# A change to a kernel

A Trainium2 kernel in Tile. Each change is traced through the code before it is run; then its result is given, and at the end why.

## The inputs

From the reference program:

~~~python
D_MODEL = 1024
BATCH = 1
SEQ = 512
DEPTH = 1
PLE_DIM = 256
CONV_WIDTH = 1024
CONV_K = 3
N_HEADS = 4
QK_DIM = 1024
V_DIM = 2048
DK = QK_DIM // N_HEADS
DV = V_DIM // N_HEADS
CHUNK = 64
EPS = 1e-6
SPLIT_SIZES = (CONV_WIDTH, CONV_WIDTH, CONV_WIDTH, CONV_WIDTH,
               QK_DIM, QK_DIM, V_DIM, V_DIM, V_DIM, N_HEADS, N_HEADS,
               D_MODEL, D_MODEL)
N_IN = sum(SPLIT_SIZES)
SPLIT_POINTS = tuple(int(s) for s in np.cumsum(SPLIT_SIZES)[:-1])
kernel_name = "hybrid_shortconv_mlstm_gated_merge"
_drawn_inputs = setup_inputs
def setup_inputs(seed: int = 0) -> dict:
    key = jax.random.key(seed)
    ks = jax.random.split(key, 16)
    nrm = jax.random.normal
    f32 = jnp.float32
    x = nrm(ks[0], (BATCH, SEQ, D_MODEL), f32)
    p = nrm(ks[1], (DEPTH, BATCH, SEQ, PLE_DIM), f32)
    g_mix = 1.0 + 0.02 * nrm(ks[2], (DEPTH, D_MODEL), f32)
    w_in = nrm(ks[3], (DEPTH, D_MODEL, N_IN), f32) * D_MODEL ** -0.5
    conv_w = nrm(ks[4], (DEPTH, CONV_K, CONV_WIDTH), f32) * CONV_K ** -0.5
    conv_b = 0.02 * nrm(ks[5], (DEPTH, CONV_WIDTH), f32)
    w_a_out = nrm(ks[6], (DEPTH, CONV_WIDTH, D_MODEL), f32) * CONV_WIDTH ** -0.5
    gb_noise = 0.1 * nrm(ks[7], (DEPTH, 2 * N_HEADS), f32)
    f_offset = jnp.concatenate([jnp.zeros((N_HEADS,), f32), jnp.linspace(3.0, 6.0, N_HEADS, dtype=f32)])
    b_gates = gb_noise + f_offset
    g_head = 1.0 + 0.02 * nrm(ks[8], (DEPTH, V_DIM), f32)
    w_b_out = nrm(ks[9], (DEPTH, V_DIM, D_MODEL), f32) * V_DIM ** -0.5
    w_o = nrm(ks[10], (DEPTH, D_MODEL, D_MODEL), f32) * D_MODEL ** -0.5
    g_ple = 1.0 + 0.02 * nrm(ks[11], (DEPTH, D_MODEL), f32)
    w_ple_gate = nrm(ks[12], (DEPTH, D_MODEL, D_MODEL), f32) * D_MODEL ** -0.5
    w_ple = nrm(ks[13], (DEPTH, PLE_DIM, D_MODEL), f32) * PLE_DIM ** -0.5
    g_final = 1.0 + 0.02 * nrm(ks[14], (D_MODEL,), f32)
    return {"x": x, "p": p, "g_mix": g_mix, "w_in": w_in, "conv_w": conv_w,
            "conv_b": conv_b, "w_a_out": w_a_out, "b_gates": b_gates,
            "g_head": g_head, "w_b_out": w_b_out, "w_o": w_o, "g_ple": g_ple,
            "w_ple_gate": w_ple_gate, "w_ple": w_ple, "g_final": g_final}
def setup_inputs(seed=0):
    import zlib
    import numpy as np
    out = dict(_drawn_inputs(seed))
    spreads = {}
    factors = {'g_mix': 4.185,
     'conv_b': 44.696,
     'g_head': 64.0,
     'g_ple': 64.0,
     'g_final': 8.251,
     'p': 8.0,
     'w_ple_gate': 8.0,
     'w_ple': 8.0}
    for name, (base, spread) in spreads.items():
        noise = np.random.default_rng([zlib.crc32(name.encode()), seed]).standard_normal(out[name].shape)
        drawn = base * np.exp(spread * noise) if base else spread * noise
        out[name] = __import__('jax').numpy.asarray(drawn.astype(out[name].dtype))
    for name, factor in factors.items():
        out[name] = (out[name] * factor).astype(out[name].dtype)
    return out
~~~

## The kernel

This version passes the check below. Parts that the changes do not touch are left out, as marked.

~~~python
from collections import deque
from contextlib import ExitStack
import concourse.bass as bass
import concourse.tile as tile
from concourse import mybir
from concourse.masks import make_identity
from concourse._compat import with_exitstack
F32 = mybir.dt.float32
F32R = mybir.dt.float32r
AF = mybir.ActivationFunctionType
ALU = mybir.AluOpType
P = 128
S = 512
NT = S // P
D = 1024
KT = D // P
PLE = 256
NH = 4
DK = 256
DV = 512
EPS = 1e-6
NEG = -1e30
LOW = 2.0 ** -32
XA, BA, CA, ZA = 0, 1024, 2048, 3072
Q, K, V, O, ZB = 4096, 5120, 6144, 8192, 10240
IG, GA, GB = 12288, 12296, 13320
HC = 4
HH = HC // 2
CW = 512
NRAW = 4
@with_exitstack
def hybrid_block(ctx, tc, x, p, g_mix, w_in, conv_w, conv_b, w_a_out, b_gates, g_head,
# ... lines 33 to 35 left out
    ET = mybir.EngineType
    ctx.enter_context(tc.manual_schedule(engines={ET.PE, ET.Activation, ET.DVE, ET.Pool}))
    const = ctx.enter_context(tc.tile_pool(name="const", bufs=1))
    wraw = ctx.enter_context(tc.tile_pool(name="wraw", bufs=NRAW))
    wsplit = ctx.enter_context(tc.tile_pool(name="wsplit", bufs=2))
    ps_mm = ctx.enter_context(tc.tile_pool(name="ps_mm", bufs=4, space=bass.MemoryType.PSUM))
    ps_x = ctx.enter_context(tc.tile_pool(name="ps_x", bufs=4, space=bass.MemoryType.PSUM))
    dram = ctx.enter_context(tc.tile_pool(name="dram", bufs=1, space=bass.MemoryType.DRAM))
    def open_pool(name, bufs=1, **kw):
        c = tc.tile_pool(name=name, bufs=bufs, reuse_waits="tile", **kw)
        return c, c.__enter__()
    def close(*cs):
        for c in cs:
            c.__exit__(None, None, None)
# ... lines 50 to 56 left out
    H2 = S // 2
    def chunk(view, k0, pieces):
        got, pos = [], 0
        for c, n in pieces:
            got.append((view[:, k0:k0 + HC, c:c + n], slice(0, HC), slice(pos, pos + n)))
            pos += n
        chunks.append(got)
        return len(chunks) - 1
    def block(view, pieces, halves=(0, HC)):
        for k0 in halves:
            operands.append((chunk(view, k0, pieces), []))
    def pair(view, p1, p2, on_dve=0):
        where = ((p1, 0), (p1, HC), (p2, HC), (p2, 0)) if on_dve == 2 else ((p1, 0), (p1, HC), (p2, 0), (p2, HC))
        b11, b21, b12, b22 = (chunk(view, k, p) for p, k in where)
        if on_dve == 2:
            b12, b22 = b22, b12
        e2, e3 = (dve if on_dve >= n else None for n in (2, 1))
        t3 = [(b12, b22, e3)]
        operands.extend([(b11, [(b11, b12, None)]), (b21, [] if e3 else t3), (b11, [(b11, b22, e2)]),
                         (b22, t3 if e3 else []), (b11, [(b11, b21, e2)]), (b12, []), (b11, [])])
# ... lines 77 to 111 left out
    for i, (r, add) in enumerate(operands):
        last_use[r] = i
        for to, c, eng in add:
# ... lines 115 to 119 left out
    def load_raw(between=None):
        i = state["raw"]
        state["raw"] += 1
        raws[i] = spare[i] if i in spare else wraw.tile([P, HC, CW], F32, name=f"wraw{i}", tag="wraw")
        for src, ks, cs in chunks[i]:
            nc.sync.dma_start(raws[i][:, ks, cs], src)
            if between:
                between = between()
        if i in begun:
            active.append(begin_sum(i))
    def add_chunk(to, c, ks):
        for src, _, cs in chunks[c]:
            nc.gpsimd.dma_start(raws[to][:, ks, cs], src[:, ks, :], accum_op=ALU.add)
    def begin_sum(i):
        yield
        yield
        for h in range(2):
            add_chunk(i, begun[i], slice(HH * h, HH * h + HH))
    def load_free():
        while state["raw"] < len(chunks):
            i = state["raw"]
            if (spare[i] is None) if i in spare else (sum(c not in spare for c in raws) >= NRAW):
                break
            load_raw()
    def split_tiles(i, h):
        parts = [wsplit.tile([P, HH, CW], F32R, name=f"w{u}{i}{h}", tag=f"w{u}{h}", align_bytes=256)
                 for u in ("hi", "lo")]
        splits.setdefault(i, []).append(parts)
        return raws[operands[i][0]][:, HH * h:HH * h + HH, :], *parts
    def split_half(i, h, e_lo=None):
        t, hi, lo = split_tiles(i, h)
        act.activation(hi, t, AF.Copy)
        (e_lo or dve).tensor_tensor(lo, t, hi.bitcast(F32), ALU.subtract)
        ks = slice(HH * h, HH * h + HH)
        for to, c, eng in operands[i][1]:
            if eng is not None:
                eng.tensor_tensor(raws[to][:, ks, :], raws[to][:, ks, :], raws[c][:, ks, :], ALU.add)
            else:
                add_chunk(to, c, ks)
        if h == 1:
            done(i)
    def done(i):
        for c in [c for c in raws if last_use[c] == i]:
            del raws[c]
        load_free()
    def queue_split():
        i = state["split"]
        if i < len(operands):
            state["split"] = i + 1
            pieces.extend((i, h) for h in range(2))
    def next_operand(follow=True):
        i = state["use"]
        state["use"] += 1
        while pieces:
            split_half(*pieces.popleft())
        if follow:
            queue_split()
        got = splits.pop(i)
        return [[got[kt // HH][u][:, kt % HH, :] for kt in range(HC)] for u in range(2)]
    def tick():
        new = [g for g in fresh if not next(g, True)]
        fresh.clear()
        if pieces:
            split_half(*pieces.popleft())
        active[:] = [g for g in active if not next(g, True)] + new
    def step(*some):
        tick()
        fresh.extend(g for g in some if g is not None)
    def drain():
        while active or fresh:
            tick()
    def mm3(ps, a, b, first, last, **kw):
        pe.matmul(ps, lhsT=a[0], rhs=b[0], start=first, stop=False, **kw)
        pe.matmul(ps, lhsT=a[0], rhs=b[1], start=False, stop=False, **kw)
        pe.matmul(ps, lhsT=a[1], rhs=b[0], start=False, stop=last, **kw)
    def cut(hi, lo, src, scale=None):
        if scale is None:
            act.activation(hi, src, AF.Copy)
            dve.tensor_tensor(lo, src, hi.bitcast(F32), ALU.subtract)
        else:
            act.activation(hi, src, AF.Copy, scale=scale)
            dve.scalar_tensor_tensor(lo, src, scale, hi.bitcast(F32), ALU.mult, ALU.subtract)
    def newton(e, a, r):
        dve.tensor_tensor(e, a, r, ALU.mult)
        dve.tensor_tensor(e, e, r, ALU.mult)
        dve.tensor_scalar(e, e, -0.5, 1.5, ALU.mult, ALU.add)
    ident = const.tile([P, P], F32, name="ident")
    make_identity(nc, ident)
    cmask = const.tile([P, P], F32, name="cmask")
# ... lines 209 to 211 left out
    mhalf = const.tile([P, NT], F32, name="mhalf")
    pool.memset(mhalf, -0.5)
    ones = const.tile([P, 1], F32, name="ones")
    dve.memset(ones, 1.0)
    c158 = const.tile([P, 1], F32, name="c158")
    dve.memset(c158, 1.875)
    ple_d = dram.tile([P, NT, D], F32, name="ple_d")
    mx_d = dram.tile([NH, S], F32, name="mx_d")
    yt_d = [dram.tile([P, 2, HC, H2], F32, name=f"yt_d{h}") for h in range(NH)]
    qk_d = {h: dram.tile([P, 4, S], F32, name=f"qk_d{h}") for h in (1, 3)}
    sg_d = [dram.tile([P, NT, CW], F32, name=f"sg_d{g}") for g in range(4)]
    z_d = {h: dram.tile([P, NT, DV], F32, name=f"z_d{h}") for h in (1, 3)}
    hn_ctx, hnp = open_pool("hn", side="right")
    hn_hi = hnp.tile([P, KT, S], F32R, name="hn_hi", align_bytes=256)
    hn_lo = hnp.tile([P, KT, S], F32R, name="hn_lo", align_bytes=256)
    hn = (hn_hi, hn_lo)
    hs_ctx, hsp = open_pool("hs", side="right")
    hs = {i: [hsp.tile([P, HC, H2], F32R, name=f"hs{i}{u}", align_bytes=256) for u in range(2)] for i in (1, 0, 3, 2)}
    tp_ctx, tp = open_pool("temps")
    def temp(tag, name=None, dt=F32):
        return tp.tile([P, S], dt, name=name or tag, tag=tag, bufs={"c": 3}.get(tag, 2))
    order = ["ma", "mb"]
    def bank(m, tag=None):
        return ps_mm.tile([P, S], F32, name="mm", tag=tag or order[m // 2], bufs=2)
    def block_fm(post=None):
        pss = [None] * 4
        for c in range(2):
            w = next_operand()
            for m in range(4):
                if c == 0:
                    pss[m] = bank(m)
                for kt in range(HC):
                    mm3(pss[m], [u[kt][:, m * P:(m + 1) * P] for u in w], [u[:, c * HC + kt, :] for u in hn],
                        c == 0 and kt == 0, c == 1 and kt == HC - 1)
                step(post(m, pss[m]) if c == 1 else None)
    def strassen(lhs, sink, fm=False, groups=1, place=None, at_once=False):
        acc, bb, cc, sn, sv = ([None, None] for _ in range(5))
        def product(j, banks, tag, task):
            for g in range(groups):
                w = next_operand()
                x = lhs[j * groups + g]
                for i in range(2):
                    if tag and g == 0:
                        banks[i] = bank(i, tag)
                    for f in (range(2) if fm else (0,)):
                        for kt in range(HC):
                            if fm:
                                f0 = (2 * i + f) * P
                                o, a, b = banks[i][:, f * H2:(f + 1) * H2], [u[kt][:, f0:f0 + P] for u in w], [u[:, kt, :] for u in x]
                            else:
                                o, a, b = banks[i], [u[:, kt, i * P:(i + 1) * P] for u in x], [u[kt] for u in w]
# ... lines 263 to 265 left out
        def snap(to, i, tag, src, scale):
            to[i] = temp(tag)
            act.activation(to[i], src, AF.Copy, scale=scale)
        def out(u, v, op, n, t):
            c = place(n, t) if place else temp("c")
            dve.tensor_tensor(c, u, v, op)
            return c
        def t1(i):
            snap(sn, i, "s", acc[i], 1.0)
            yield
        def t2(i):
            c = out(sn[i], bb[i], ALU.add, 0, i)
            yield
            yield from sink(0, i, c)
        def t3(i):
            snap(sv, i, "v", cc[i], 1.0)
            yield
        def t5(i):
            snap(sn, i, "s", acc[i], -1.0)
            c = out(sn[i], cc[i], ALU.subtract, 1, i)
            yield
            yield from sink(1, i, c)
        def t6(i):
            snap(sn, i, "s", acc[i], -1.0)
            c = out(sn[i], sv[i], ALU.subtract, 1, 2 + i)
            if not at_once:
                yield
            yield from sink(1, 2 + i, c)
# ... lines 294 to 302 left out
    def sink_conv(c, zb, ya, last):
# ... lines 304 to 307 left out
        def turned():
            pts = [ps_x.tile([P, S], F32, name="ptu", tag="x") for _ in range(2)]
            for f in range(2):
                for t in range(NT):
                    pe.transpose(pts[f][:, t * P:(t + 1) * P], um[:, t, f * P:(f + 1) * P], ident)
            return pts
        def taps(f, pt):
            for j in (1, 0):
                to = v[:, f, 2 - j:]
                dve.scalar_tensor_tensor(to, pt[:, :S - 2 + j], w[f][j], to, ALU.mult, ALU.add)
        def gated(f):
            dve.tensor_tensor(v[:, f, :], v[:, f, :], g[:, f, :], ALU.mult)
        def high(f):
            act.activation(ya[0][:, c + f, :], v[:, f, :], AF.Copy)
        def rest(f):
            dve.tensor_tensor(ya[1][:, c + f, :], v[:, f, :], ya[0][:, c + f, :].bitcast(F32), ALU.subtract)
        def move(i, on_dve, of=blocks, to=g):
            k, q = divmod(i, P // B)
            src = of[k * B:(k + 1) * B].rearrange("p t (f q a) -> p t f q a", q=P // B, a=B)[:, :, :, q]
            dst = to[q * B:(q + 1) * B].rearrange("p f (t b a) -> p t f b a", t=NT, a=B)[:, :, :, k]
            if on_dve:
                dve.tensor_copy(dst, src)
            else:
                act.activation(dst, src, AF.Copy)
        def first_tap(f, pt):
            act.activation(v[:, f, :], pt, AF.Identity, scale=w[f][2], bias=b[f])
        def after():
            yield
            late = not ya
            if late:
                ya.extend(hp.tile([P, KT, S], F32R, name=f"ya{i}", tag=t, align_bytes=256) for i, t in enumerate(("qk", "vv")))
# ... lines 339 to 341 left out
            else:
                plan = ((2, []), (2, [0]), (2, [1]), (3, []), (3, []), (4, []))
            pts = turned()
            todo = deque(range((P // B) ** 2))
            for i, (n, firsts) in enumerate(plan):
                for f in firsts:
                    first_tap(f, pts[f])
                if i in (4, 5):
                    taps(i - 4, pts[i - 4])
                for _ in range(n):
                    move(todo.popleft(), False)
                yield
            assert not todo
            for some in (gated, high):
                for f in range(2):
                    some(f)
# ... lines 358 to 361 left out
        def after_last():
            yield
            bu = zb[:, :, :H2]
            for t in range(0, NT, 2):
                dve.transpose(bu[:, t:t + 2, :], um[:, t:t + 2, :])
# ... lines 367 to 376 left out
            for f in range(2):
                taps(f, ut[:, f, :])
            for some in (gated, high, rest):
                for f in range(2):
                    some(f)
                yield
        def product_of(t, x, y):
            dve.tensor_tensor(um[:, t, :], x, y, ALU.mult)
            if t == NT - 1:
                active.append(after_last() if last else after())
            yield
        def sink(n, t, src):
            if n == 0:
                if t < 2:
                    dve.tensor_tensor(um[:, t, :], src[:, :H2], src[:, H2:], ALU.mult)
                    return
                x = temp("c", "cx")[:, :H2]
                act.activation(x, src[:, :H2], AF.Copy)
                active.append(product_of(t, x, src[:, H2:]))
                yield
            elif t % 2:
                bs, zs = (zb[:, t - 1:t + 1, i * H2:(i + 1) * H2] for i in range(2))
                z = temp("e", "cz").rearrange("p (t f) -> p t f", t=2)
                act.activation(z, zs, AF.Sigmoid)
                dve.tensor_tensor(bs, bs, zs, ALU.mult)
# ... lines 402 to 405 left out
        return sink
    start_ctx, sp = open_pool("start")
    pin = sp.tile([P, NT, PLE], F32, name="pin", tag="hsf0", align_bytes=256)
    p_v = p[0, 0].rearrange("(t p) c -> p t c", p=P)
    state["raw"] = 1
    raws[0] = wraw.tile([P, HC, CW], F32, name="wraw0", tag="wraw")
    def load_ple(q, queue=nc.sync):
        src, ks, cs = chunks[0][q]
        queue.dma_start(raws[0][:, ks, cs], src)
    for i, queue in enumerate((nc.sync, nc.scalar)):
        queue.dma_start(pin[:, 2 * i:2 * i + 2, :], p_v[:, 2 * i:2 * i + 2, :])
    for q in range(2):
        load_ple(q)
    warm, *ptp = (ps_x.tile([P, S], F32, name="ptp", tag="x") for _ in range(3))
    zeros = [nc.const_aps.tensor(0.0, [P, n], F32).bitcast(F32R) for n in (P, S)]
    for _ in range(8):
        pe.matmul(warm, lhsT=zeros[0], rhs=zeros[1], start=True, stop=True)
    pT = [sp.tile([P, 2, S], F32R, name=f"pT{i}", tag="pT" if i else "hsf1", align_bytes=256) for i in range(2)]
    wg = sp.tile([P, KT, P], F32R, name="wg", align_bytes=256)
    prow = sp.tile([64, P], F32, name="prow")
    wg_raw = sp.tile([P, KT, 2 * NH], F32, name="wg_raw")
    bg = sp.tile([NH, 2], F32, name="bg")
    ss = sp.tile([P, NT], F32, name="ss")
    tmp = [sp.tile([P, NT], F32, name=f"rtmp{i}") for i in range(3)]
    ples = [temp(u, f"ple{i}") for i, u in enumerate("cccessvv")]
    xin = sp.tile([P, NT, D], F32, name="xin", tag="xin")
    hnf = sp.tile([P, KT, S], F32, name="hnf")
    sq = hnf[:, 0:2, :].rearrange("p k s -> p (k s)")
    x_v = x[0].rearrange("(t p) d -> p t d", p=P)
    for t in range(NT):
        nc.sync.dma_start(xin[:, t, :], x_v[:, t, :])
        if t % 2:
            load_ple(2 + t // 2)
    pool.memset(wg.bitcast(F32), 0.0)
    nc.sync.dma_start(prow[0:8, :], g_mix[0].rearrange("(c p) -> c p", p=P))
    nc.sync.dma_start(prow[8:32, :], conv_w[0].rearrange("j (c p) -> (j c) p", p=P))
    nc.sync.dma_start(prow[32:40, :], conv_b[0].rearrange("(c p) -> c p", p=P))
    nc.sync.dma_start(prow[40:56, :], g_head[0].rearrange("(c p) -> c p", p=P))
    nc.sync.dma_start(prow[56:64, :], g_ple[0].rearrange("(c p) -> c p", p=P))
    load_raw()
    nc.sync.dma_start(wg_raw, w_in_v[:, :, IG:IG + 2 * NH])
    nc.sync.dma_start(bg, b_gates[0].rearrange("(g h) -> h g", g=2))
    prm = const.tile([P, 64], F32, name="prm")
    gm = prm[:, 0:8]
    cw = prm[:, 8:32]
    cb = prm[:, 32:40]
    gh = prm[:, 40:56]
    gp = prm[:, 56:64]
    def turn_p(k):
        for t in range(NT):
            pe.transpose(ptp[k][:, t * P:(t + 1) * P], pin[:, t, k * P:(k + 1) * P], ident)
    def square_x(t):
        act.activation(sq, xin[:, t, :], AF.Square, accum_out=ss[:, t:t + 1])
    def power_x(t):
        dve.tensor_scalar(tmp[0][:, t:t + 1], ss[:, t:t + 1], 1.0 / D, EPS, ALU.mult, ALU.add)
        pool.tensor_tensor(tmp[1][:, t:t + 1], tmp[0][:, t:t + 1], mhalf[:, :1], ALU.pow)
    def newton_x(t):
        a, r, e = (u[:, t:t + 1] for u in tmp)
        dve.scalar_tensor_tensor(e, r, a, r, ALU.mult, ALU.mult)
        dve.tensor_scalar(e, e, -0.5, 1.5, ALU.mult, ALU.add)
    def scale_x(t, cs):
        dve.tensor_scalar(xin[:, t, cs], xin[:, t, cs], *(u[:, t:t + 1] for u in tmp[1:]), ALU.mult, ALU.mult)
    def turn_x(k, ts=range(NT), pt=None):
        if pt is None:
            pt = ps_x.tile([P, S], F32, name="pt", tag="x")
        for t in ts:
            pe.transpose(pt[:, t * P:(t + 1) * P], xin[:, t, k * P:(k + 1) * P], ident)
        return pt
    def cut_x(k, pt):
        cut(hn_hi[:, k, :], hn_lo[:, k, :], pt, gm[:, k:k + 1])
    def join_x(k):
        dve.tensor_tensor(hnf[:, k:k + 2, :], hn_hi[:, k:k + 2, :].bitcast(F32), hn_lo[:, k:k + 2, :].bitcast(F32), ALU.add)
    def keep_ple(t, n, on_dve=False):
        u, ps = ples[4 * n + t], pss[n, t]
        if on_dve:
            dve.tensor_copy(u, ps)
        else:
            act.activation(u, ps, AF.Copy)
    for h in range(2):
        split_tiles(0, h)
    def quarter(q):
        hi, lo = (u[:, q % HH, :] for u in splits[0][q // HH])
        return hi, lo, raws[0][:, q, :]
    def high(q):
        hi, _, raw = quarters[q]
        act.activation(hi, raw, AF.Copy)
    def low(hi, lo, src):
        dve.tensor_tensor(lo, src, hi.bitcast(F32), ALU.subtract)
    quarters = [quarter(q) for q in range(4)]
    whi, wlo = ([u[i] for u in quarters] for i in range(2))
    splits.pop(0)
    state["split"] = 2
    state["use"] = 1
    del raws[0]
    pss = {(0, t): bank(t) for t in range(NT)}
    PART = [(0, 0), (1, 0), (0, 1)]
    def ple_pass(n, k, i, ts=range(NT)):
        u, v = PART[i]
        for t in ts:
            pe.matmul(pss[n, t], lhsT=pT[u][:, k, t * P:(t + 1) * P], rhs=(whi, wlo)[v][2 * n + k],
                      start=(k, i) == (0, 0), stop=(k, i) == (1, 2))
    first, second = (0, 1), (2, 3)
    turn_p(0)
    dve.tensor_copy(pT[0][:, 0, :], ptp[0])
    high(0)
    low(pT[0][:, 0, :], pT[1][:, 0, :], ptp[0])
    low(*quarters[0])
    turn_p(1)
    high(1)
    low(*quarters[1])
    cut(pT[0][:, 1, :], pT[1][:, 1, :], ptp[1])
    for t in first:
        square_x(t)
    for i in range(3):
        ple_pass(0, 0, i)
    for t in range(NT):
        for i in range(3):
            ple_pass(0, 1, i, (t,))
    whole, front, back = slice(0, D), slice(0, CW), slice(CW, D)
    power_x(0)
    keep_ple(0, 0, True)
    high(2)
    newton_x(0)
    power_x(1)
    scale_x(0, whole)
    keep_ple(1, 0)
    keep_ple(2, 0)
    low(*quarters[2])
    newton_x(1)
    for cs in (front, back):
        scale_x(1, cs)
    for t in second:
        square_x(t)
    power_x(2)
    dve.tensor_copy(whi[3], quarters[3][2])
    power_x(3)
    keep_ple(3, 0)
    for t in second:
        newton_x(t)
        scale_x(t, front)
    pss.update({(1, t): ps_x.tile([P, S], F32, name="mmp", tag="x") for t in range(NT)})
    for i in range(3):
        ple_pass(1, 0, i)
    pts = [turn_x(k, first, bank(k)) for k in range(HC - 1)]
    pe.transpose(pts[2][:, H2:H2 + 64], prow, ident[:64, :64])
    for i in range(2):
        ple_pass(1, 1, i)
    pts.append(turn_x(HC - 1, first, bank(HC - 1)))
    dve.tensor_copy(prm, pts[2][:, H2:H2 + 64])
    low(*quarters[3])
    split_half(1, 0)
    for k in range(HC):
        turn_x(k, second, pts[k])
    ple_pass(1, 1, 2)
    for k in range(HC):
        if k == HC - 1:
            keep_ple(0, 1)
        cut_x(k, pts[k])
        if k == 1:
            for t in second:
                scale_x(t, back)
    for t in range(1, NT):
        keep_ple(t, 1)
    split_half(1, 1, pool)
    for g in range(2):
        src = wg_raw[:, :, g * NH:(g + 1) * NH]
        dve.tensor_copy(wg[:, :, 32 * g:32 * g + NH], src)
        dve.tensor_tensor(wg[:, :, 64 + 32 * g:64 + 32 * g + NH], src,
                          wg[:, :, 32 * g:32 * g + NH].bitcast(F32), ALU.subtract)
    for n in range(2):
        for t in range(NT):
            nc.sync.dma_start(ple_d[:, t, n * CW:(n + 1) * CW], ples[4 * n + t])
    load_free()
    pss = [bank(m) for m in range(4)]
    state["use"] = 2
    state["split"] = 3
    w = splits.pop(1)
    for h in range(2):
        for m in range(4):
            for kt in range(HH):
                mm3(pss[m], [u[:, kt, m * P:(m + 1) * P] for u in w[h]], [u[:, h * HH + kt, :] for u in hn],
                    h == 0 and kt == 0, False)
            if HC * h + m in range(1, HC + 1):
                k = HC * h + m + HC - 1
                cut_x(k, turn_x(k))
            if h and m % 2:
                split_half(2, m // 2)
            if m % 2:
                join_x(HC * h + m - 1)
    def left():
        a11, a12 = (hnf[:, c * HC:(c + 1) * HC, :H2] for c in range(2))
        a21, a22 = (hnf[:, c * HC:(c + 1) * HC, H2:] for c in range(2))
        hsf = [sp.tile([P, HC, H2], F32, name=f"hsf{i}", tag=f"hsf{i}", align_bytes=256) for i in range(2)]
        yield
# ... lines 600 to 604 left out
        yield
        low = None
        for i, src, scale in ((0, hsf[0], 1.0), (3, a12, 1.0), (1, hsf[1], -1.0), (2, a21, 1.0)):
            act.activation(hs[i][0], src, AF.Copy, scale=scale)
            if low:
                dve.scalar_tensor_tensor(*low)
            low = (hs[i][1], src, scale, hs[i][0].bitcast(F32), ALU.mult, ALU.subtract)
            yield
        dve.scalar_tensor_tensor(*low)
    hq = [[u[:, c * HC:(c + 1) * HC, v * H2:(v + 1) * H2] for u in hn] for c, v in ((0, 0), (1, 0), (1, 1))]
    hn_lhs = [hq[0], hq[1], hs[0], hs[3], hs[1], hs[2], hq[2]]
    def keep_qk(m, ps, wait=None):
        u = temp("eevv"[m], "qk_s")
        act.activation(u, ps, AF.Copy)
        if wait is None:
            nc.gpsimd.dma_start(qk_d[1][:, m, :], u)
        else:
            wait.append(u)
        yield
    B = nc.vector.STREAM_SQUARE_SIZE
    rows32 = sp.tile([B, 8, S], F32, name="rows", tag="xin")
    rows = rows32[:NH]
    turned = sp.tile([B, 14, P], F32, name="turned")
    li, lf, la, u1, off, bcf, ul0f, mxf = (rows[:, i, :] for i in range(8))
    bc, ul0, mx, lfv = (u.rearrange("h (t l) -> h t l", l=P) for u in (bcf, ul0f, mxf, lf))
    PAIR = {(j, t): t * (t + 1) // 2 + j for t in range(NT) for j in range(t + 1)}
    ul = rows[:, 2:5, :].rearrange("h a b -> h (a b)").rearrange("h (n s) -> h n s", s=P)
    mrow = lf
    carry = const.tile([NH, NT], F32, name="carry")
# ... lines 634 to 677 left out
    colsb = const.tile([P, 56], F32, name="colsb")
    enm = const.tile([P, NT, NH], F32, name="enm")
    cols = const.tile([P, 8, NT], F32, name="cols")
    w = next_operand()
    psg = ps_x.tile([P, S], F32, name="psg", tag="x")
    for k in range(KT):
        pe.matmul(psg, lhsT=wg[:, k, :], rhs=hn_hi[:, k, :], start=k == 0, stop=False)
        pe.matmul(psg, lhsT=wg[:, k, :], rhs=hn_lo[:, k, :], start=False, stop=k == KT - 1)
    active.append(gate_rows())
    active.append(left())
# ... lines 688 to 692 left out
    def sink_gate(g):
        def sink(n, t, src):
            sg = temp("e", "sg") if n == 0 and t > 1 else src
            act.activation(sg, src, AF.Sigmoid)
            nc.gpsimd.dma_start(sg_d[g + n][:, t, :], sg)
            yield
        return sink
# ... lines 700 to 703 left out
    POFF = [0, 512, 896, 1152]
    T0 = [0, 128, 256, 384]
    def ptile(u, j, t):
        a = POFF[j] + (t - j) * P
        return u[:, a:a + P]
    def turning(h, half, place=None):
        both = hp.tile([P, 2, NT, DV], F32, name="yc", tag="vv", align_bytes=256)
# ... lines 711 to 718 left out
        def turn(y, t):
            dve.transpose(blocks[:, t % n, :], y[:, t, :])
        def move(i, on_dve):
            b, q = divmod(i, P // B)
            src = blocks[b * B:(b + 1) * B].rearrange("p t (v q a) -> p t v q a", q=P // B, a=B)[:, :, :, q]
            dst = spread[q * B:(q + 1) * B].rearrange("p v (t b a) -> p t v b a", t=n, a=B)[:, :, :, b]
            if on_dve:
                dve.tensor_copy(dst, src)
            else:
                act.activation(dst, src, AF.Copy)
        def put(i, queue=nc.gpsimd):
            queue.dma_start(yt_d[h][:, i], spread if half else spread[:, :, i * H2:(i + 1) * H2])
        return turn, move, put, spare
    def moves(move, plan):
        todo = deque(range((P // B) ** 2))
        for n_act, n_dve in plan:
            for i in range(max(n_act, n_dve)):
                if i < n_act:
                    move(todo.popleft(), False)
                if i < n_dve:
                    move(todo.popleft(), True)
            yield
        assert not todo
# ... lines 742 to 761 left out
    def qk_tile():
        both = hp.tile([P, 2, 4, S], F32R, name="qk", tag="qk", align_bytes=256)
        return [both[:, i] for i in range(2)]
    def recut(h, raw, qk):
        for _ in range(7):
            yield
        for m in range(4):
            nc.sync.dma_start(raw[:, m, :], qk_d[h][:, m, :])
        for _ in range(5):
            yield
        qk.extend(qk_tile())
        for m in range(4):
            cut(qk[0][:, m, :], qk[1][:, m, :], raw[:, m, :])
            if m < 3:
                yield
    den, dabs, inv, hss, hr, *htmp = (cols[:, i, :] for i in range(8))
    mxbs = []
    def load_maxima(h):
        mxbs.append(hq2.tile([P, S], F32, name="mxb"))
        nc.scalar.dma_start(mxbs[0], mx_d[h].partition_broadcast(P))
    def scores(h, qk, pr, pp, done):
# ... lines 783 to 792 left out
        mxd = hq2.tile([P, NT, P], F32, name="mxd")
# ... lines 794 to 798 left out
        for k in range(NT + 3):
            if k < NT:
                t0 = min(T0[k], 256)
                sc[k] = ps_x.tile([P, S], F32, name="sc", tag="x")
# ... lines 803 to 838 left out
    def head(h, qk):
        vv = []
        def sink_qk(n, t, src):
            fs, ps = slice(2 * (t % 2), 2 * (t % 2) + 2), slice(t // 2 * H2, (t // 2 + 1) * H2)
            src = src.rearrange("p (f s) -> p f s", f=2)
            if n == 1:
                nc.gpsimd.dma_start(qk_d[h + 1][:, fs, ps], src)
                return
            for _ in range(4 if t < 2 else 0):
                yield
            if not qk:
                qk.extend(qk_tile())
            cut(*[u[:, fs, ps] for u in qk], src)
            yield
        if h == 2:
            strassen(hn_lhs, sink_qk, True)
        pr = [hq2.tile([P, 1280], F32R, name=f"pr{i}", align_bytes=256) for i in range(2)]
        pp = hq2.tile([P, 1280], F32, name="pp")
        gt = []
        def sink_vo(n, t, src):
            if n == 0:
                for _ in range(2 if t < 2 and h else 0):
                    yield
                if not vv:
                    both = hp.tile([P, 2, NT, DV], F32R, name="vv", tag="vv", align_bytes=256)
# ... lines 864 to 875 left out
        def scored():
            both = hp.tile([P, 2, NT, DV], F32, name="gty", tag="qk", align_bytes=256)
            gt.extend(both[:, i] for i in range(2))
            if h % 2:
                nc.gpsimd.dma_start(gt[0], z_d[h])
# ... lines 881 to 883 left out
        def weighted_sum(t, ps):
            dve.tensor_scalar(y[:, t, :], ps, inv[:, t:t + 1], None, ALU.mult)
            junk = temp("e", "junk")
            act.activation(junk, y[:, t, :], AF.Square, accum_out=hss[:, t:t + 1])
            if (h, t) == (NH - 1, NT - 1):
                yield from rsqrt()
            yield
        for t in range(NT):
            ps = ps_x.tile([P, S], F32, name="pv", tag="x")
# ... lines 893 to 895 left out
        def norm(t):
            dve.scalar_tensor_tensor(y[:, t, :], y[:, t, :], hr[:, t:t + 1], gt[:, t, :], ALU.mult, ALU.mult)
        def rsqrt():
            a, r, e = htmp
            dve.tensor_scalar(a, hss, 1.0 / DV, EPS, ALU.mult, ALU.add)
            pool.tensor_tensor(r, a, mhalf, ALU.pow)
            yield
            newton(e, a, r)
            dve.tensor_tensor(hr, r, e, ALU.mult)
            for t in range(NT) if h % 2 else ():
                norm(t)
                if t == 1:
                    yield
# ... lines 909 to 948 left out
    m = mp.tile([P, NT, D], F32, name="m", tag="m")
    cv_ctx, cvp = open_pool("conv")
    zb = cvp.tile([P, NT, S], F32, name="zb")
# ... lines 952 to 956 left out
    yf = {h: (wbp if h == 3 else yfp).tile([P, 2, HC, H2], F32, name=f"yf{h}", tag=f"yf{h}", align_bytes=256) for h in (0, 2, 1, 3)}
    for h in (0, 2, 1, 3):
        nc.gpsimd.dma_start(yf[h], yt_d[h])
    hsf = wbp.tile([P, 2, HC, H2], F32, name="yhs", tag="yhs", align_bytes=256)
    hsf = [hsf[:, g] for g in range(2)]
    units = {}
    def left_high(k):
        j, g = divmod(k, 2)
        a11, a21, a12, a22 = (yf[2 * g + r][:, v] for r, v in ((0, 0), (0, 1), (1, 0), (1, 1)))
        src = (a11, a12, hsf[g], a12, a11, a21, a22)[j]
        both = wbp.tile([P, 2, HC, H2], F32R, name=f"l{k}", tag=f"ring{k % 3}", align_bytes=256)
        units[k] = [both[:, u] for u in range(2)]
        scale = -1.0 if j == 4 else 1.0
        act.activation(units[k][0], src, AF.Copy, scale=scale)
        return lambda: dve.scalar_tensor_tensor(both[:, 1], src, scale, both[:, 0].bitcast(F32), ALU.mult, ALU.subtract)
    def scale_head(h):
        for v in range(HC):
            act.activation(yf[h][:, :, v, :], yf[h][:, :, v, :], AF.Copy, scale=gh[:, HC * h + v:HC * h + v + 1])
# ... lines 975 to 998 left out
    def first_quarter(i):
        if i == 12:
            first.append(sgp.tile([P, 2, CW], F32, name="mblocks", align_bytes=256))
        if i in (13, 14):
            dve.transpose(first[0][:, i - 13, :], m[:, i - 13, :CW])
        for b, q in (divmod(j, P // B) for j in range(*{18: (0, 4), 20: (4, 9), 21: (9, 16)}.get(i, (0, 0)))):
            src = first[0][b * B:(b + 1) * B].rearrange("p t (v q a) -> p t v q a", q=P // B, a=B)[:, :, :, q]
            dst = f22[q * B:(q + 1) * B].rearrange("p v (t b a) -> p t v b a", t=2, a=B)[:, :, :, b]
            act.activation(dst, src, AF.Copy)
    first = []
    def left_heads():
        yield
        for k in range(3, 14):
# ... lines 1012 to 1018 left out
            if k == 5:
                spare[place_b12] = wbp.tile([P, HC, CW], F32, name="wraws", tag="yhs", align_bytes=256)
# ... lines 1021 to 1026 left out
    def load_gate(to):
        if todo:
            n, t = todo.popleft()
            nc.gpsimd.dma_start(to, sg_d[n][:, t, :])
            sgb.append(to)
    def gate_conv(n):
        sga = [temp(u, "sga") for u in ("ssvv", "sscc")[n]]
        for t in range(NT):
            nc.sync.dma_start(sga[t], sg_d[2 + n][:, t, :])
        def post(t, ps):
            dve.tensor_tensor(m[:, t, n * CW:(n + 1) * CW], sga[t], ps, ALU.mult)
            yield
        return post
    active.append(left_first())
    pss = {(n, t): ps_x.tile([P, S], F32, name="mma", tag="x") if n else bank(t) for n in range(2) for t in range(NT)}
    post = [gate_conv(0)]
    for c in range(2):
# ... lines 1044 to 1059 left out
        if c == 0:
            close(cv_ctx)
            sg_ctx, sgp = open_pool("gates")
            for i in range(4):
                load_gate(temp("e", "sgb") if i > 1 else sgp.tile([P, S], F32, name=f"sgx{i}"))
    la = hp.tile([P, 2, 2, HC, H2], F32R, name="la", tag="qk", align_bytes=256)
    xr = hp.tile([P, NT, D], F32, name="xr", tag="vv", align_bytes=256)
    xs = [xr[:, (t + 2) % NT, :] for t in range(NT)]
# ... lines 1068 to 1072 left out
    def quarter_turned(h, n):
        pts = [ps_x.tile([P, S], F32, name="pth", tag="x") for _ in range(2)]
        for i in range(HC):
            for t in range(2):
                k = n * HC + i
                pe.transpose(pts[i // 2][:, (i % 2) * H2 + t * P:(i % 2) * H2 + (t + 1) * P],
                             m[:, 2 * h + t, k * P:(k + 1) * P], ident)
        return [(slice(2 * i, 2 * i + 2), pts[i].rearrange("p (f s) -> p f s", f=2)) for i in range(2)]
    def cut_quarter(to, q):
        for ks, pt in q:
            cut(*[u[:, ks, :] for u in to], pt)
    made = []
    def keep_quarter(to, q):
        for ks, pt in q:
            act.activation(to[:, ks, :], pt, AF.Copy)
    def lefts_1():
        assert len(made) == 14 or max(made) >= 11
        q = quarter_turned(0, 1)
        yield
        keep_quarter(f21, q)
        yield
        yield
        dve.tensor_tensor(f1, f22, f21, ALU.subtract)
        yield
        yield
        cut(*o_s1, f1)
    def lefts_2():
        q = quarter_turned(1, 1)
        yield
        cut_quarter(o_a11, q)
        yield
        for ks, pt in q:
            f11.append((ks, temp("c", "f11")))
            act.activation(f11[-1][1].rearrange("p (f s) -> p f s", f=2), pt, AF.Copy)
    def lefts_3():
# ... lines 1108 to 1124 left out
        u = yfp.tile([P, 2, HC, H2], F32R, name="lc", tag="yf2", align_bytes=256)
# ... lines 1126 to 1131 left out
    def sink_heads(n, t, src):
        sg = sgb.popleft()
        mc = m[:, t, n * CW:(n + 1) * CW]
        dve.tensor_tensor(sg, sg, src, ALU.mult)
        dve.tensor_tensor(mc, mc, sg, ALU.add)
        yield
        if n == 1 and t % 2:
            active.append((lefts_1, lefts_2)[t // 2]())
        yield
        load_gate(sg)
    def load_x():
        for i, t in enumerate((2, 3, 0, 1)):
            if i % 2 == 0:
                yield
            for n in range(2):
                nc.scalar.dma_start(xs[t][:, n * CW:(n + 1) * CW], x[0, t * P:(t + 1) * P, n * CW:(n + 1) * CW])
# ... lines 1148 to 1153 left out
    ls = wop.tile([P, 2, 2, HC, H2], F32R, name="ls", tag="ls", align_bytes=256)
    o_s4, o_s3 = ([ls[:, i, v] for v in range(2)] for i in range(2))
    lb = ep.tile([P, 2, 2, HC, H2], F32R, name="lb", tag="lb", align_bytes=256)
    o_s2, o_a12 = ([lb[:, i, v] for v in range(2)] for i in range(2))
    gfin = ep.tile([P, D], F32, name="gfin")
    ess = ep.tile([P, NT, 2], F32, name="ess")
    etot = ep.tile([P, NT], F32, name="etot")
    er = ep.tile([P, NT], F32, name="er")
    etmp = [ep.tile([P, NT], F32, name=f"etmp{i}") for i in range(3)]
    half = [slice(0, CW), slice(CW, D)]
    ple = {}
    def load_ends():
        u = wop.tile([P, NT, D], F32, name="ple", tag="ls", align_bytes=256)
        for t in (2, 3, 0, 1):
            nc.sync.dma_start(u[:, t, :], ple_d[:, t, :])
            ple[t] = u[:, t, :]
        nc.sync.dma_start(gfin, g_final.partition_broadcast(P))
    h2 = {}
    def turn_to(h, n):
        if h not in h2:
            u = (hp if h else ep).tile([P, 2, KT, H2], F32R, name="h2", tag=("lb", "qk")[h], align_bytes=256)
            h2[h] = [u[:, v] for v in range(2)]
        pts = [ps_x.tile([P, S], F32, name="ptk", tag="x") for _ in range(2)]
        at = [pts[i % 2][:, i // 2 * H2:(i // 2 + 1) * H2] for i in range(HC)]
        for i in range(HC):
            for t in range(2):
                k = n * HC + i
                pe.transpose(at[i][:, t * P:(t + 1) * P], xs[2 * h + t][:, k * P:(k + 1) * P], ident)
        yield
        if (h, n) == (0, 0):
# ... lines 1184 to 1187 left out
        to = yf[1][:, 1]
# ... lines 1189 to 1195 left out
    def residual(row, n, op, src, last):
        def post(i):
            t = 2 * (2 - row) + i
            sl = xs[t][:, half[n]]
            dve.tensor_tensor(sl, sl, src[i], op)
            at_once = (row, n) == (2, 0)
# ... lines 1202 to 1212 left out
    def square(t, n):
        act.activation(temp("c", "esq"), xs[t][:, half[n]], AF.Square, accum_out=ess[:, t, n:n + 1])
    for left, banks, tag, row, n, op, last in (
            (o_a11, acc, order[0], 1, 0, ALU.add, False),
# ... lines 1217 to 1224 left out
        for i in range(2):
            if tag:
                banks[i] = ps_x.tile([P, S], F32, name="mmb", tag="x") if tag == "x" else bank(i, tag)
# ... lines 1228 to 1232 left out
    def norm_scale():
        yield
        a, r, e = etmp
        dve.tensor_tensor(etot, ess[:, :, 0], ess[:, :, 1], ALU.add)
        dve.tensor_scalar(a, etot, 1.0 / D, EPS, ALU.mult, ALU.add)
        pool.tensor_tensor(r, a, mhalf, ALU.pow)
        yield
        newton(e, a, r)
        dve.tensor_tensor(er, r, e, ALU.mult)
    active.append(norm_scale())
    fss = ep.tile([P, NT, 4], F32, name="fss")
    xg = mp.tile([P, NT, D], F32, name="xg", tag="m")[:, :, half[0]]
    def gated(ps, t, c):
        sl = xs[t][:, c]
        g = temp("e")[:, :c.stop - c.start]
        act.activation(g, ps, AF.Sigmoid, scale=er[:, t:t + 1])
        dve.tensor_tensor(g, g, ple[t][:, c], ALU.mult)
        dve.tensor_tensor(sl, sl, g, ALU.add)
    def squares(t, c, i, on_dve=False):
        if on_dve:
            junk = temp("c")[:, :c.stop - c.start]
            dve.scalar_tensor_tensor(junk, xs[t][:, c], 1.0, xs[t][:, c], ALU.mult, ALU.mult, accum_out=fss[:, t, i:i + 1])
            return
        act.activation(temp("c")[:, :c.stop - c.start], xs[t][:, c], AF.Square, accum_out=fss[:, t, i:i + 1])
    def gate_embedding(t, ps):
        gated(ps, t, half[0])
        yield
        squares(t, half[0], 0)
        pool.tensor_tensor(xg[:, t, :], xs[t][:, half[0]], gfin[:, half[0]], ALU.mult)
    def lhs_x(t, k):
        return [u[:, k, t % 2 * P:(t % 2 + 1) * P] for u in h2[t // 2]]
    pss = [None] * NT
    w = {}
    for c, ts in ((0, (2, 3)), (1, (2, 3)), (1, (0, 1)), (0, (0, 1))):
# ... lines 1267 to 1269 left out
        for t in ts:
            if begin:
                pss[t] = bank(t)
            for kt in range(HC):
                mm3(pss[t], lhs_x(t, c * HC + kt), [u[kt] for u in w[c]], begin and kt == 0, not begin and kt == HC - 1)
# ... lines 1275 to 1277 left out
    base = ep.tile([P, NT], F32, name="base")
    wl = []
    def last_part(t, cs, a, b, ps):
        for c in cs:
            if c == len(wl):
                wl.append(next_operand())
            for kt in range(HC):
                mm3(ps[:, :b - a], lhs_x(t, c * HC + kt), [u[kt][:, a:b] for u in wl[c]], c == 0 and kt == 0, c == 1 and kt == HC - 1)
            tick()
    fs = ep.tile([P, NT], F32, name="fs")
    def power(t, i):
        a, r, _ = (u[:, t:t + 1] for u in etmp)
        dve.tensor_scalar(a, fss[:, t, i:i + 1], 1.0 / D, base[:, t:t + 1], ALU.mult, ALU.add)
        pool.tensor_tensor(r, a, mhalf[:, :1], ALU.pow)
    def final_scale(t):
        a, r, e = (u[:, t:t + 1] for u in etmp)
        dve.scalar_tensor_tensor(e, r, a, r, ALU.mult, ALU.mult)
        dve.tensor_scalar(e, e, -0.5, 1.5, ALU.mult, ALU.add)
        dve.tensor_tensor(fs[:, t:t + 1], r, e, ALU.mult)
    def final(t, n, on_act=False):
        y = temp("sv"[n], "y")
        f = fs[:, t:t + 1]
        if n:
            dve.scalar_tensor_tensor(y, xs[t][:, half[n]], f, gfin[:, half[n]], ALU.mult, ALU.mult)
        elif on_act:
            act.activation(y, xg[:, t, :], AF.Copy, scale=f)
        else:
            dve.tensor_scalar(y, xg[:, t, :], f, None, ALU.mult)
        (nc.scalar if on_act and t == NT - 1 else nc.sync).dma_start(out[0, t * P:(t + 1) * P, half[n]], y)
    pss = [bank(t) for t in range(NT)]
    for t in range(2):
        last_part(t, [0], 0, CW, pss[t])
    drain()
    for t in range(3):
        last_part(t, [1] if t < 2 else [0, 1], 0, CW, pss[t])
    psl = ps_x.tile([P, S], F32, name="mml", tag="x")
    last_part(3, [0, 1], 0, CW // 2, pss[3])
    last_part(3, [0, 1], CW // 2, CW, psl)
    dve.tensor_scalar(base, fss[:, :, 0], 1.0 / D, EPS, ALU.mult, ALU.add)
    dve.tensor_scalar(base[:, 3:4], base[:, 3:4], LOW, None, ALU.mult)
    q = [slice(CW, CW + CW // 2), slice(CW + CW // 2, D)]
    gated(pss[0], 0, half[1])
    squares(0, half[1], 1)
# ... lines 1321 to 1325 left out
    for n in range(2):
        final(0, n)
    final_scale(1)
    for n in range(2):
        final(1, n)
    gated(pss[2], 2, half[1])
    squares(2, half[1], 1)
    power(2, 1)
    gated(pss[3][:, :CW // 2], 3, q[0])
    squares(3, q[0], 1)
    final_scale(2)
    final(2, 1)
    dve.tensor_scalar(base[:, 3:4], fss[:, 3, 1:2], LOW / D, base[:, 3:4], ALU.mult, ALU.add)
    gated(psl[:, :CW // 2], 3, q[1])
    a, r, e = (u[:, 3:4] for u in etmp)
    act.activation(e, ones, AF.Abs_reciprocal_sqrt)
    squares(3, q[1], 2, True)
    act.activation(r, fss[:, 3, 2:3], AF.Abs_reciprocal_sqrt, scale=LOW / D, bias=base[:, 3:4])
    dve.tensor_scalar(a, fss[:, 3, 2:3], LOW / D, base[:, 3:4], ALU.mult, ALU.add)
    final(2, 0, True)
    dve.scalar_tensor_tensor(e, r, a, r, ALU.mult, ALU.mult)
    dve.tensor_scalar(a, e, 0.375, -1.25, ALU.mult, ALU.add)
    dve.scalar_tensor_tensor(e, e, a, c158, ALU.mult, ALU.add)
    dve.scalar_tensor_tensor(fs[:, 3:4], r, LOW ** 0.5, e, ALU.mult, ALU.mult)
    final(3, 0, True)
    final(3, 1)
    close(ep_ctx, mp_ctx, hp_ctx, tp_ctx, wo_ctx, yf_ctx)
_INS = ["x", "p", "g_mix", "w_in", "conv_w", "conv_b", "w_a_out", "b_gates", "g_head",
        "w_b_out", "w_o", "g_ple", "w_ple_gate", "w_ple", "g_final"]
def kernel(**inputs):
    import numpy as np
    import concourse.bacc as bacc
    from concourse.bass_utils import run_bass_kernel_spmd as run
    nc = bacc.Bacc("TRN2", target_bir_lowering=False, num_devices=1)
    arrays, args = {}, []
    for name in _INS:
        a = np.ascontiguousarray(inputs[name])
        arrays[f"in_{name}"] = a
        args.append(nc.dram_tensor(f"in_{name}", a.shape, mybir.dt.from_np(a.dtype), kind="ExternalInput").ap())
    args.append(nc.dram_tensor("out_0", (1, S, D), F32, kind="ExternalOutput").ap())
# ... lines 1366 to 1370 left out
~~~

## The check

Each version is built for the chip and then run in the instruction-level simulator with its race detector on. The run must end, and the outputs must be finite and agree with the reference within bounds. A version can fail by a data race, a semaphore race, a deadlock, NaN or inf, wrong values, a read of memory that it has not written, or a refusal by the build. The simulator fills memory that was never written with NaN and refuses most reads of bytes that still belong to an earlier tile. Tile gives a tile its slot at its first write; tiles of one tag take their slots in the order in which the code first writes them, while other ready work may be reordered; a deadlock over slots is found when the kernel is built. The race detector takes semaphore waits and drains, with what follows from them, as order. Queue order serves between TensorE's matmuls and transposes, except in the row-tile case below; on another engine it does not order a compute instruction's write after an earlier compute instruction's read, whatever the distance. It also counts as data races, when nothing orders them, two engines on one PSUM bank and 32-partition quadrant, reads included; two matmuls from different row tiles of one tiling mode into one bank and quadrant; and two Pool instructions in which different Q7 cores both read or both write the same 16 partitions, the cores being counted from each operand's start partition. A wait on an engine's compute instruction covers its earlier compute instructions. Most reads of SBUF or PSUM bytes last written under another tensor's name are refused, padding included.

## Change 1, to the kernel above

~~~diff
--- before.py
+++ after.py
@@ -423,6 +423,11 @@
     pT = [sp.tile([P, 2, S], F32R, name=f"pT{i}", tag="pT" if i else "hsf1", align_bytes=256) for i in range(2)]
     wg = sp.tile([P, KT, P], F32R, name="wg", align_bytes=256)
     prow = sp.tile([64, P], F32, name="prow")
+    nc.scalar.dma_start(prow[0:8, :], g_mix[0].rearrange("(c p) -> c p", p=P))
+    nc.scalar.dma_start(prow[8:32, :], conv_w[0].rearrange("j (c p) -> (j c) p", p=P))
+    nc.scalar.dma_start(prow[32:40, :], conv_b[0].rearrange("(c p) -> c p", p=P))
+    nc.scalar.dma_start(prow[40:56, :], g_head[0].rearrange("(c p) -> c p", p=P))
+    nc.scalar.dma_start(prow[56:64, :], g_ple[0].rearrange("(c p) -> c p", p=P))
     wg_raw = sp.tile([P, KT, 2 * NH], F32, name="wg_raw")
     bg = sp.tile([NH, 2], F32, name="bg")
     ss = sp.tile([P, NT], F32, name="ss")
@@ -437,11 +442,6 @@
         if t % 2:
             load_ple(2 + t // 2)
     pool.memset(wg.bitcast(F32), 0.0)
-    nc.sync.dma_start(prow[0:8, :], g_mix[0].rearrange("(c p) -> c p", p=P))
-    nc.sync.dma_start(prow[8:32, :], conv_w[0].rearrange("j (c p) -> (j c) p", p=P))
-    nc.sync.dma_start(prow[32:40, :], conv_b[0].rearrange("(c p) -> c p", p=P))
-    nc.sync.dma_start(prow[40:56, :], g_head[0].rearrange("(c p) -> c p", p=P))
-    nc.sync.dma_start(prow[56:64, :], g_ple[0].rearrange("(c p) -> c p", p=P))
     load_raw()
     nc.sync.dma_start(wg_raw, w_in_v[:, :, IG:IG + 2 * NH])
     nc.sync.dma_start(bg, b_gates[0].rearrange("(g h) -> h g", g=2))
@@ -518,10 +518,13 @@
         square_x(t)
     for i in range(3):
         ple_pass(0, 0, i)
+    pe.transpose(warm[:, :64], prow, ident[:64, :64])
+    dve.tensor_copy(prm, warm[:, :64])
     for t in range(NT):
         for i in range(3):
             ple_pass(0, 1, i, (t,))
     whole, front, back = slice(0, D), slice(0, CW), slice(CW, D)
+    part = sp.tile([P, 1], F32, name="part")
     power_x(0)
     keep_ple(0, 0, True)
     high(2)
@@ -532,12 +535,13 @@
     keep_ple(2, 0)
     low(*quarters[2])
     newton_x(1)
-    for cs in (front, back):
-        scale_x(1, cs)
-    for t in second:
-        square_x(t)
+    scale_x(1, front)
+    square_x(2)
     power_x(2)
-    dve.tensor_copy(whi[3], quarters[3][2])
+    act.activation(sq[:, front], xin[:, 3, front], AF.Square, accum_out=ss[:, 3:4])
+    dve.scalar_tensor_tensor(sq[:, back], xin[:, 3, back], 1.0, xin[:, 3, back], ALU.mult, ALU.mult, accum_out=part)
+    high(3)
+    dve.tensor_tensor(ss[:, 3:4], ss[:, 3:4], part, ALU.add)
     power_x(3)
     keep_ple(3, 0)
     for t in second:
@@ -547,22 +551,20 @@
     for i in range(3):
         ple_pass(1, 0, i)
     pts = [turn_x(k, first, bank(k)) for k in range(HC - 1)]
-    pe.transpose(pts[2][:, H2:H2 + 64], prow, ident[:64, :64])
-    for i in range(2):
-        ple_pass(1, 1, i)
+    ple_pass(1, 1, 0)
     pts.append(turn_x(HC - 1, first, bank(HC - 1)))
-    dve.tensor_copy(prm, pts[2][:, H2:H2 + 64])
-    low(*quarters[3])
-    split_half(1, 0)
     for k in range(HC):
         turn_x(k, second, pts[k])
-    ple_pass(1, 1, 2)
+    low(*quarters[3])
+    for i in (1, 2):
+        ple_pass(1, 1, i)
+    split_half(1, 0)
     for k in range(HC):
         if k == HC - 1:
             keep_ple(0, 1)
         cut_x(k, pts[k])
         if k == 1:
-            for t in second:
+            for t in range(1, NT):
                 scale_x(t, back)
     for t in range(1, NT):
         keep_ple(t, 1)
@@ -585,9 +587,9 @@
             for kt in range(HH):
                 mm3(pss[m], [u[:, kt, m * P:(m + 1) * P] for u in w[h]], [u[:, h * HH + kt, :] for u in hn],
                     h == 0 and kt == 0, False)
-            if HC * h + m in range(1, HC + 1):
-                k = HC * h + m + HC - 1
-                cut_x(k, turn_x(k))
+            if HC * h + m in (2, 4):
+                for k in range(HC * h + m + 2, HC * h + m + 4):
+                    cut_x(k, turn_x(k))
             if h and m % 2:
                 split_half(2, m // 2)
             if m % 2:
@@ -1348,7 +1350,10 @@
     dve.scalar_tensor_tensor(e, e, a, c158, ALU.mult, ALU.add)
     dve.scalar_tensor_tensor(fs[:, 3:4], r, LOW ** 0.5, e, ALU.mult, ALU.mult)
     final(3, 0, True)
-    final(3, 1)
+    y = temp("v", "y")
+    for c in q:
+        dve.scalar_tensor_tensor(y[:, c.start - CW:c.stop - CW], xs[3][:, c], fs[:, 3:4], gfin[:, c], ALU.mult, ALU.mult)
+        nc.sync.dma_start(out[0, 3 * P:, c], y[:, c.start - CW:c.stop - CW])
     close(ep_ctx, mp_ctx, hp_ctx, tp_ctx, wo_ctx, yf_ctx)
 _INS = ["x", "p", "g_mix", "w_in", "conv_w", "conv_b", "w_a_out", "b_gates", "g_head",
         "w_b_out", "w_o", "g_ple", "w_ple_gate", "w_ple", "g_final"]
~~~

### Trace

1. Hunks, in order.
 - (a) The five `prow` DMAs move from `nc.sync` to `nc.scalar`, right after `prow` is made.
 - (b) The sync copies of those five are removed.
 - (c) The transpose of `prow` now goes to `warm[:, :64]` (tag "x"), `prm` is copied from there, and a new `part` [P,1] appears in `sp`.
 - (d) `scale_x(1, back)` is delayed, row tile 3's square is split between ACT and DVE, and `whi[3]` comes from ACT through `high(3)`.
 - (e) Passes of `ple_pass(1, 1, i)`, `low(*quarters[3])` and `split_half(1, 0)` are reordered. The back scaling covers t = 1..3.
 - (f) `cut_x(k, turn_x(k))` for k = 4..7 goes in pairs at positions 2 and 4.
 - (g) The last output half is made and stored as two 256-column pieces in a "v" temp.

2. `prow` loading. The ranges 0:8, 8:32, 32:40, 40:56 and 56:64 cover all 64 partitions, with 512 bytes each. ACT's earlier instructions are only a DMA of `pin`, so no issue waits on later PE work. The sole reader is `pe.transpose(warm[:, :64], prow, ident[:64, :64])`, later in program order, and its wait on the five DMAs comes from Tile's tracking of the tile. What the removed sync DMAs wrote was read only by the old transpose.

3. The transpose's target. `warm, *ptp` makes three tiles: `warm`, `ptp[0]`, `ptp[1]`. Tag "x" has four slots. `warm` held eight closed matmuls (`stop=True`), and the transpose writes [128, 64] from K=64, fp32 in and fp32 out. Columns 0:64 are fully written before `dve.tensor_copy(prm, warm[:, :64])`. Could this be a row-tile clash? Both the warm-up matmuls (K=128) and the transpose (K=64) start at row 0, so there are no two different row tiles of one mode. DVE's read waits on PE, and the bank's next PE writer waits on that read.

4. Slots of "x". `pss[1, 0..3]` need four tiles. One slot is unused, and the other three free after `prm`'s copy, `low(pT[0][:, 0, :], ...)` and `cut(pT[0][:, 1, :], ...)`. All three are earlier in DVE and ACT order than anything that waits on `ple_pass(1, 0, ...)`. DVE's `prm` copy waits on the PE transpose, which waits on DMAs only, so there is no cycle.

5. Is `prm` written before use? The name is made before `turn_p`. Its first printed use is `cut_x(0, pts[0])` with `gm[:, 0:1]`, after the copy. The old placement in `pts[2][:, H2:H2 + 64]` was overwritten by `turn_x(2, second, pts[2])`, which still writes columns 256:512. `pts[2]` is therefore complete without it.

6. Row tile 3's square. `sq` is `hnf[:, 0:2, :]` flattened to 1024 columns.
 - ACT's `square_x(2)` writes 0:1024. ACT then writes 0:512 again with `accum_out=ss[:, 3:4]`, while DVE writes 512:1024 with `accum_out=part`.
 - The DVE write follows ACT's write of the same bytes across engines, which is a tracked dependency.
 - Both DVE inputs are the same SBUF range at partition 0, and the scalar is an immediate, so the operands are legal and no quadrants differ.
 - `dve.tensor_tensor(ss[:, 3:4], ss[:, 3:4], part, ALU.add)` follows both writers, and `power_x(3)` reads the sum afterwards.
 - The total is the sum over 512+512 columns = D, which matches `1.0 / D`.
 - `scale_x(3, front)` overwrites `xin` only after ACT's read of it, again across engines and tracked.

7. Is `xin[:, 1, 512:1024]` read unscaled? The `first` transposes use k = 0..3, columns 0:512, scaled by `scale_x(1, front)`. Columns from 512 are first transposed for k = 4, after the cut loop where at k == 1 `for t in range(1, NT): scale_x(t, back)` has run. Tile 0 was scaled whole. `tmp[1]` and `tmp[2]` column 1 stay intact, since later `power_x` and `newton_x` calls touch columns 2 and 3. Each half is scaled exactly once.

8. The PLE passes. Group (1, t) gets (k,i) = (0,0) with start, then (0,1), (0,2), (1,0), (1,1), and (1,2) with stop: six passes, each once. For k=1 the weight index is 3. `whi[3]` is written by `high(3)` before pass 0, and `wlo[3]` by `low(*quarters[3])` before pass 2, which is `PART[2] = (0, 1)`. Quarter 3 of `raws[0]` was loaded by `load_ple(3)` at t=3. The transposes between the passes go to the ps_mm banks, so no open group loses its bits.

9. ps_mm slots. `bank(0..3)` for `pts` reuse those of `pss[0, t]`, freed by `keep_ple(0..3, 0)`. All four are emitted earlier, and on ACT only `high(3)` and the squares stand among them, waiting on DMA or DVE rather than on the later PE work. `split_half(1, 0)` takes the second of two slots per wsplit tag, so it needs no release. Its raw tile comes from the unchanged `load_raw()`.

10. The paired cuts. At position 2, k = 4, 5; at position 4 (h=1, m=0), k = 6, 7.
 - `join_x(HC * h + m - 1)` runs at position 1 (k 0,1), 3 (2,3), 5 (4,5) and 7 (6,7), each after its cuts.
 - The matmuls of this loop read `h * HH + kt` = 0..3 only.
 - The "x" slots come from `keep_ple(0..3, 1)`, all emitted before. Two at once out of four fit, and the next pair waits on cuts that need no later PE work.
 - `join_x(0)` overwrites `sq`, whose contents nobody reads.

11. Space. Known tiles in bytes: wraw 32768, wsplit 32768, hn 32768, hs 32768, temps 18432, start about 57248, const about 1824; together 208576. Against about 212,800 that leaves about 4,200, less alignment and any unseen tile. `part` adds 4 bytes of data, 32 if padded. Part of `gate_rows` is left out, so the sum cannot be finished, but the growth is tiny.

12. The final stores. `q` is 512:768 and 768:1024, so `y` columns are 0:256 and 256:512, and `gfin[:, c]` and `xs[3][:, c]` use the same absolute columns. `out[0, 3 * P:, c]` is rows 384..511, shape [128, 256]. DVE's second write and the first DMA's read touch disjoint bytes. `fs[:, 3:4]` is written before. The "v" slot waits on an earlier `y` store, as `final(3, 1)` required. Does the outer name `y`, bound here, reach a closure? This binding stands after `drain()` and the last task, so no pending generator sees it.

13. Weighing. No fault was found. The riskiest new access is DVE's write of `sq[:, back]` with `part`, beside ACT's square; distinct accumulators, tracked cross-engine order and the later add close it. Next is the reuse of `warm`, closed by `dve.tensor_copy(prm, warm[:, :64])` being emitted before the `pss[1, t]` tiles. The small remaining doubt is space and the unseen lines. The forecast is that the version passes.

Verdict before the run: it passes the check (chance of passing: 88 in 100).

### Result

The version passed the check.

## Why change 1 passed

A near version read memory that it had not written, or went out of bounds:

~~~text
RuntimeError: Attempt to read data for sbuf tensor wlo01_186 (id: 48) accessed memory that's uninitialized
~~~

From that version to this one:

~~~diff
--- before.py
+++ after.py
@@ -556,7 +556,7 @@
     for k in range(HC):
         turn_x(k, second, pts[k])
+    low(*quarters[3])
     for i in (1, 2):
         ple_pass(1, 1, i)
-    low(*quarters[3])
     split_half(1, 0)
     for k in range(HC):
~~~

The place most easily broken is the third PLE pass over column half 1, k = 1. `PART[2]` is `(0, 1)`, so `ple_pass(1, 1, 2)` multiplies by `wlo[2 * 1 + 1]`, that is `wlo[3]`. Quarter 3 lies in `splits[0][1]`, whose low tile is named `wlo01`. The only write of that slice is `low(*quarters[3])`. In the passing version the line stands after the `turn_x(k, second, pts[k])` loop and before `for i in (1, 2):`, so the matmuls are traced after the subtraction and Tile makes them wait for it.

The near version had the same line after that loop. A read traced ahead of its only write gets no edge to it, and the simulator stopped at `wlo01_186` as uninitialized. The one difference is the position of this line, so the message fits exactly this read. Pass 1 uses `PART[1] = (1, 0)`, hence `whi[3]`, which `high(3)` fills before `ple_pass(1, 0, i)`. The kernel before the change was safe too: `low(*quarters[3])` preceded the separate `ple_pass(1, 1, 2)`. The deciding rule, that Tile tracks dependencies in the order of the code, comes from the code's tracing model; the message gives the unwritten read.

On a chip. No chip run of this version is shown, and a pass in the simulator leaves that open.

The trace in hindsight. Step 8 decided it: it names `PART[2] = (0, 1)` and puts `low(*quarters[3])` before pass 2, the very order the near version broke. Step 13 ranks "DVE's write of `sq[:, back]`" as the riskiest access and does not mention `wlo[3]`.

Step 9 is false where it says "on ACT only `high(3)` and the squares stand among them": `high(2)` also stands between `keep_ple(0, 0, True)` and `keep_ple(1, 0)`, and the first of the four copies is on DVE. The conclusion survives.

Step 4 is false where it says that the `prow` transpose "waits on DMAs only": it also reads `ident`, and it stands on PE behind `ple_pass(0, 0, i)`, which waits on the cuts of `pT` and of quarter 0 by ACT and DVE. All of those are emitted before the `prm` copy, so there is still no cycle.

Step 10 is loose where it says "the next pair waits on cuts": k = 4..7 are four "x" tiles for four slots, all released by `keep_ple(0..3, 1)`, so k = 6, 7 need not wait for the cuts of k = 4, 5.

Step 11's sum recounts to 208576 bytes, leaving about 4,200; unseen tiles kept it open. The pass settles that space doubt for the build, and the unseen lines for the simulator.

To carry over. When a hi/lo split or the matmul passes that use it are moved, map each pass through its index table to the exact slice it reads, and check that the slice's only writer stands earlier in the code.
